# A change to a kernel

A Trainium2 kernel in Tile. Each change is traced through the code before it is run; then its result is given, and at the end why.

## The inputs

From the reference program:

~~~python
D_MODEL = 1024
BATCH = 1
SEQ = 256
DEPTH = 1
HEAD_DIM = 64
ATTN_GROUPS = ((128, 1), (512, 4), (2048, 16))
N_GROUPS = len(ATTN_GROUPS)
ATTN_HEADS_PER_GROUP = 4
ATTN_GROUP_WIDTH = ATTN_HEADS_PER_GROUP * HEAD_DIM
Q_BLOCK = 128
ROPE_THETA = 10000.0
RWKV_HEADS = 8
RWKV_WIDTH = RWKV_HEADS * HEAD_DIM
DECAY_LORA = 32
ICLR_LORA = 32
GATE_LORA = 96
RWKV_GN_EPS = 64e-5
D_FF = 4 * D_MODEL
PLE_DIM = 256
NORM_EPS = 1e-6
ATTN_QKV_COLS = 3 * N_GROUPS * ATTN_GROUP_WIDTH
RWKV_SPLITS = (RWKV_WIDTH, 2 * RWKV_WIDTH, 3 * RWKV_WIDTH,
               3 * RWKV_WIDTH + DECAY_LORA, 3 * RWKV_WIDTH + DECAY_LORA + ICLR_LORA)
RWKV_COLS = 3 * RWKV_WIDTH + DECAY_LORA + ICLR_LORA + GATE_LORA
GATE_COLS = 2 * D_MODEL
IN_COLS = ATTN_QKV_COLS + RWKV_COLS + GATE_COLS
SB_HEADS = 4
DSA_HEADS = 4
NSA_HEADS = 4
BRANCH_WIDTH = 4 * HEAD_DIM
IDX_HEADS = 4
IDX_DIM = 64
DSA_TOPK = 256
CMP_LEN = 32
CMP_STRIDE = 16
CMP_HIDDEN = 128
SEL_LEN = 64
SEL_TOPN = 16
WINDOW = 512
def setup_inputs(seed=0):
    out = dict(first_inputs(seed))
    for name, value in second_inputs(seed + 1).items():
        if name != "x":
            out[name + "_2"] = value
    return out
def setup_inputs(seed=0):
    import zlib
    import numpy as np
    out = dict(_drawn_inputs(seed))
    spreads = {}
    factors = {'rwkv_k_k': 6.16,
     'rwkv_k_a': 3.393,
     'rwkv_ln_w': 3.925,
     'rwkv_ln_b': 4.059,
     'mix_post_norm': 3.843,
     'ffn_pre_norm': 4.05,
     'ffn_post_norm': 4.598,
     'ple_post_norm': 4.829,
     'norm_mix_2': 3.307,
     'cmp_pos_k_2': 8.0,
     'cmp_w1_k_2': 3.588,
     'cmp_w2_k_2': 3.198,
     'cmp_pos_v_2': 6.583,
     'norm_mem_q_2': 8.0,
     'norm_mem_kv_2': 8.0,
     'norm_ffn_2': 2.813}
    for name, (base, spread) in spreads.items():
        noise = np.random.default_rng([zlib.crc32(name.encode()), seed]).standard_normal(out[name].shape)
        drawn = base * np.exp(spread * noise) if base else spread * noise
        out[name] = __import__('jax').numpy.asarray(drawn.astype(out[name].dtype))
    for name, factor in factors.items():
        out[name] = (out[name] * factor).astype(out[name].dtype)
    return out
~~~

## The kernel

This version passes the check below. Parts that the changes do not touch are left out, as marked.

~~~python
import math
from contextlib import ExitStack
import numpy as np
import concourse.bass as bass
import concourse.tile as tile
from concourse import mybir
from concourse._compat import with_exitstack
F32 = mybir.dt.float32
F32R = mybir.dt.float32r
I32 = mybir.dt.int32
AF = mybir.ActivationFunctionType
# ... lines 12 to 19 stand in the diff
NEG = -1e30
DECAY = math.exp(-0.5)
# ... lines 22 to 25 left out
_POFF = {}
# ... lines 27 to 30 left out
NPAR = _o
# ... lines 32 to 54 left out
    groups = []
    for window, dil in ((128, 1), (512, 4), (2048, 16)):
        groups.append((k <= q) & (q - k <= window) & ((q - k) % dil == 0))
    add = lambda ok: np.where(ok, 0.0, NEG)
# ... lines 59 to 77 left out
    cs, sn = np.cos(ang), np.sin(ang)
# ... lines 79 to 88 left out
class Kern:
    def __init__(self, ctx, tc, I, out, dbg=None):
        self.ctx, self.tc, self.nc, self.I, self.out, self.dbg = ctx, tc, tc.nc, I, out, dbg or {}
        nc = self.nc
        pool = lambda name, bufs, **k: ctx.enter_context(tc.tile_pool(name=name, bufs=bufs, reuse_waits="tile", **k))
        self.cp = pool("const", 1)
        self.wr = pool("wraw", 4)
        self.wp = [(pool("wh", 4), pool("wl", 4))]
        self.wi = 0
        self.sm = pool("small", 4)
        self.sm0 = self.sm
        self.sm1 = pool("small1", 2)
# ... lines 101 to 110 stand in the diff
        self.streams = {n: (tp("pw_" + n, b), self.sm0 if n == "w" else self.sm1)
                        for n, b in streams.items()}
        self.stream(next(iter(streams)))
# ... lines 114 to 124 stand in the diff
        return self.cst[name]
    def p(self, name, k=0):
        o = _POFF[name] + k
        return self.par[:, o:o + 1]
    def dump(self, name, ap, dst=None):
# ... lines 130 to 143 stand in the diff
                nc.sync.dma_start(raw[:, :, off:off + src.shape[1]], src[k0 * P:(k0 + n) * P, :].rearrange("(k p) c -> p k c", p=P))
            nc.scalar.copy(h, raw)
            nc.vector.tensor_tensor(l, raw, h.bitcast(F32), op=ALU.subtract)
            res += [(h[:, k, :], l[:, k, :]) for k in range(n)]
        return res
# ... lines 149 to 152 left out
    def ksteps(nk, cw):
        step = max(1, min(nk, 1024 // cw))
# ... lines 155 to 157 left out
    def mm_b(self, ps, m, xh, xl, k, w, cs, cw, first, last):
        mm = self.nc.tensor.matmul
        h = xh[:, m, k, :]
        l = xl[:, m, k, :]
        mm(ps, h, w[0][:, cs:cs + cw], start=first, stop=False)
        mm(ps, h, w[1][:, cs:cs + cw], start=False, stop=False)
        mm(ps, l, w[0][:, cs:cs + cw], start=False, stop=last)
    def mm_a(self, ps, xh, xl, k, w, cs, first, last):
        mm = self.nc.tensor.matmul
        h = w[0][:, cs:cs + P]
        l = w[1][:, cs:cs + P]
# ... lines 169 to 185 stand in the diff
        cw = sum(n for _, n in pieces)
        starts = list(range(0, cw, P)) if starts is None else starts
        pool, tag = (self.pw, "w") if work else (self.pa, "acc")
        banks = [pool.tile([P, 2, 256], F32, name="acca", tag=tag) for _ in range((len(starts) + 1) // 2)]
        step = self.ksteps(nk, cw)
        for k0 in range(0, nk, step):
            srcs, o = [], 0
            for c0, n in pieces:
                srcs.append((w[k0 * P:(k0 + step) * P, c0:c0 + n], o))
                o += n
            ws = self.wload(srcs, step, cw)
            for i, cs in enumerate(starts):
                for k in range(step):
                    self.mm_a(banks[i // 2][:, i % 2, :], xh, xl, k0 + k, ws[k], cs, k0 + k == 0 and i % 2 == 0,
                              k0 + k == nk - 1 and (i % 2 == 1 or i == len(starts) - 1))
        for i in range(len(starts)):
            consume(i, banks[i // 2][:, i % 2, :])
    def rsqrt(self, ms, n, mul, add, floor=None):
        nc = self.nc
        v, h, t, y = (self.sm.tile([P, 8], F32, name=f"rs{i}", tag=f"rs{i}")[:, :n] for i in range(4))
        nc.vector.tensor_scalar(v, ms, float(mul), float(add), op0=ALU.mult, op1=ALU.add)
        nc.vector.tensor_scalar(y.bitcast(I32), v.bitcast(I32), 1, None, op0=ALU.logical_shift_right)
# ... lines 208 to 210 left out
        for _ in range(3):
            nc.vector.tensor_tensor(t, y, y, op=ALU.mult)
            nc.vector.tensor_tensor(t, t, h, op=ALU.mult)
            nc.vector.scalar_tensor_tensor(y, t, 1.5, y, op0=ALU.subtract, op1=ALU.mult)
        return y
# ... lines 216 to 238 stand in the diff
        return a if isinstance(a, list) else [a[:, 0:512], a[:, 512:1024]]
    def transposed(self, src, m, x, nk=8):
        nc = self.nc
        xh, xl = x
        for k0 in range(0, nk, 4):
# ... lines 244 to 253 stand in the diff
            xn = self.jk.tile([P, 512], F32, name="xn", tag="xn" + self.sn, bufs=2)
            if rstd is None:
                nc.vector.tensor_tensor(xn, s, g, op=ALU.mult)
            else:
                nc.vector.scalar_tensor_tensor(xn, s, rstd, g, op0=ALU.mult, op1=ALU.mult)
            self.transposed(xn, m, [t[:, :, 4 * c:4 * c + 4, :] for t in x], nk=4)
    def xtile(self, pool, name, nk=8):
        return tuple(pool.tile([P, 2, nk, P], F32R, name=name + e, tag=name + e) for e in "hl")
    @staticmethod
    def ktiles(x, sl):
        return [t[:, :, sl, :].rearrange("p m k t -> p k m t") for t in x]
    def bcast(self, pool, name, n, **kw):
        t = pool.tile([P, n], F32, name="bc_" + name, **(kw or dict(tag="bc_" + name)))
        ap = self.I[name]
        src = ap[0:1, :] if len(ap.shape) == 2 else ap.rearrange("(o n) -> o n", o=1)
        self.nc.gpsimd.dma_start(t, src.to_broadcast([P, n]))
        return t
    def softmax_rows(self, segs, dst, guard=False):
# ... lines 272 to 276 left out
        for i, (ps, mask) in enumerate(segs):
# ... lines 278 to 284 left out
        nc.scalar.activation(dst, dst, AF.Exp, bias=mx[:, 0:1], scale=-1.0, accum_out=den)
# ... lines 286 to 300 left out
        for dst, h0 in outs:
# ... lines 302 to 306 left out
    def attn4(self, ws, m, w, q, k, mask, v, t=""):
        nc = self.nc
        nk = w // P
        den = self.sm.tile([P, 4], F32, name="den4", tag="den4")
        e = ws.tile([P, 4, S], F32, name="e4", tag="e4" + t)
        for par in range(2):
# ... lines 313 to 351 left out
        nc.vector.scalar_tensor_tensor(dst, d, mu, zz, op0=ALU.mult, op1=ALU.add)
    def rwkv_lora(self, pl, x):
        nc = self.nc
        W = self.I["w_in"]
        base = 2304
        shifted = lambda dst, ps, mu: self.rwkv_shift(pl, dst, ps, mu)
        A = pl["a"]
        one = pl["one"]
# ... lines 360 to 365 left out
        nc.scalar.activation(TW[0:32, :], lA[0:32, :], AF.Tanh)
        SG = A.tile([P, S], F32, name="SG", tag="r")
        nc.scalar.activation(SG, lB, AF.Tanh, scale=0.5)
        nc.vector.tensor_scalar(SG, SG, 0.5, 0.5, op0=ALU.mult, op1=ALU.add)
# ... lines 370 to 381 stand in the diff
            ps = self.pw.tile([P, 512], F32, name="lwps", tag="w")
            nc.tensor.matmul(ps, TW[:, m * P:(m + 1) * P], w2, start=True, stop=True)
            nc.scalar.activation(lw[:, m, :], ps, AF.Tanh, scale=0.5)
# ... lines 385 to 389 left out
        pa = self.par[:, _POFF["a0"]:_POFF["a0"] + 4]
# ... lines 391 to 395 left out
    def rwkv_pair(self, pl, q, j, st, x):
        nc = self.nc
        A = pl["a"]
        B = pl["b"]
# ... lines 400 to 404 left out
        ps = self.pw.tile([P, S], F32, name="aps", tag="w")
        nc.tensor.matmul(ps, q["a2"][:, j * P:(j + 1) * P], q["lB"][0:32, :], start=True, stop=True)
        nc.scalar.activation(tha, ps, AF.Tanh, bias=hp[:, j:j + 1], scale=0.5)
# ... lines 408 to 411 left out
        nc.scalar.activation(sq, k, AF.Square, scale=self.p("k_k", j))
        ps = self.pw.tile([P, S], F32, name="ssps", tag="w")
# ... lines 414 to 417 left out
        nc.scalar.activation(rn, rn, AF.Exp, scale=-0.5)
# ... lines 419 to 445 left out
        wl = B.tile([P, 4], F32, name="wl", tag="wl4", bufs=2)
# ... lines 447 to 467 left out
            ps = self.pw.tile([P, 4, P], F32, name="gt", tag="w")
# ... lines 469 to 473 left out
        for src, dst, o in ((rava, AV, 1), (bks.rearrange("p c (s t) -> p c s t", t=64), BK, 0)):
# ... lines 475 to 482 left out
        for e in range(2):
            pr = slice(64 * e, 64 * e + 64)
            nc.gpsimd.tensor_copy(Nf[pr], GT[pr, :, e, 64:128])
        bd = st["bd"][0]
        bcast64 = lambda n: self.c(n)[:, None, :].to_broadcast([P, 4, 64])
        def blockdiag(dst, src, mask=None):
            ps = self.pw.tile([64, 4, P], F32, name="bdps", tag="w")
            for c in range(4):
                nc.tensor.transpose(ps[:, c, :], src[:, c, :], self.ident)
            for e in range(2):
# ... lines 493 to 498 stand in the diff
                nc.tensor.matmul(ps[:, c, :], lhs[:, c, :], rhs[:, c], start=True, stop=True)
            return ps
        BDN = blockdiag(bd[0], Nf)
        NY = B.tile([P, 4, 2, 64], F32, name="NY", tag="NY", bufs=3)
        nc.vector.tensor_tensor(NY[:, :, 0, :], Nf, bcast64("msk16"), op=ALU.mult)
# ... lines 504 to 517 stand in the diff
                NY2 = n
            else:
                ps = mm4(BD, NY2[:, :, 1, :], 64)
                Y = B.tile([P, 4, 64], F32, name="Y", tag="Y", bufs=2)
# ... lines 522 to 528 stand in the diff
            yield
            ps = mm4(BD, X, 64)
            Y2 = B.tile([P, 4, 64], F32, name="Y", tag="Y", bufs=2)
            nc.vector.tensor_tensor(Y2, Y, ps, op=ALU.add)
            Y = Y2
# ... lines 534 to 537 left out
        ps = self.pw.tile([P, 4, 64], F32, name="x0ps", tag="w")
# ... lines 539 to 543 left out
        ps = self.pw.tile([P, 4, 64], F32, name="abps", tag="w")
# ... lines 545 to 549 left out
        ps = self.pw.tile([P, 4, 64], F32, name="u0ps", tag="w")
# ... lines 551 to 556 left out
        halves = [slice(0, 64), slice(64, 128)]
# ... lines 558 to 563 left out
                ps = self.pw.tile([P, 64], F32, name="ups", tag="w")
# ... lines 565 to 588 left out
        T = pl["t"]
# ... lines 590 to 614 left out
        W = self.I["w_in"]
        qT = A["one"].tile([P, 6, S], F32, name="qT")
        kT = A["one"].tile([P, 6, S], F32, name="kT")
        v = A["one"].tile([P, 2, 768], F32, name="vtok")
# ... lines 619 to 637 left out
    def dilated_attention(self, A, qkv, x):
        nc = self.nc
        qT, kT, v = qkv
        for m in range(2):
            w = P * (m + 1)
            o = A["t"].tile([P, 4, 64], F32, name="oat", tag="oat")
            for h in range(4):
# ... lines 645 to 671 left out
                for i in range(n):
                    g, kt = i // (m + 1), i % (m + 1)
                    nc.tensor.matmul(ops, eT[:, i, :], v[:, kt, g * 256 + h * 64:g * 256 + h * 64 + 64], start=i == 0, stop=i == n - 1)
                nc.vector.reciprocal(den, den)
                nc.vector.tensor_scalar(o[:, h, :], ops, den, None, op0=ALU.mult)
# ... lines 677 to 754 stand in the diff
            ps = [[self.pa.tile([P, 512], F32, name="accf", tag="acc") for _ in range(2)] for _ in range(2)]
            for g in range(lead, ng):
                if len(todo) > 1:
                    out(*todo.pop(0))
                hl = hid()
                act(hp, x, w_in, g * width, nt, *hl)
                out(*todo.pop(0))
                todo.append((g, *hl))
                if g - lead < len(aside):
# ... lines 764 to 774 stand in the diff
        ws = [sum((load(k0, g * nt * P) for k0 in range(0, 8, 2)), []) for g in range(len(hid))]
        for m in range(2):
            for g, hl in enumerate(hid):
                ps = self.pa.tile([P, 512], F32, name="fb", tag="acc")
# ... lines 779 to 782 left out
    def act_relu2(self, hp, x, w, c0, nt, hh=None, hl=None):
# ... lines 784 to 793 left out
        for k0 in range(0, 8, 2):
# ... lines 795 to 798 left out
        for i, ps in enumerate(banks):
            q = fun(ps.rearrange("p a t -> p (a t)")).rearrange("p (a m t) -> p a m t", a=2, m=2)
            self.split(q, *self.ktiles((hh, hl), slice(2 * i, 2 * i + 2)))
    def act_swiglu(self, hp, x, w, c0, nt, hh=None, hl=None):
# ... lines 803 to 816 left out
        for k0 in range(0, 8, 2):
# ... lines 818 to 825 left out
    def right(self, name, bufs=1):
        return self.tc.tile_pool(name=name, bufs=bufs, side="right", reuse_waits="tile")
    def block1(self, R, U):
        nc, tc, I, h = self.nc, self.tc, self.I, self.h
        mk = lambda es, name, bufs: es.enter_context(tc.tile_pool(name=name, bufs=bufs, reuse_waits="tile"))
        with ExitStack() as es:
            up = mk(es, "u1", 1)
            uT = self.xtile(up, "uT")
            ep = ExitStack()
# ... lines 835 to 850 stand in the diff
                    y=pl["one"].tile([P, 2, 8, 64], F32, name="yt"),
                    S=[[pl["one"].tile([P, 2, 64], F32, name=f"S{a}{b}") for b in range(2)] for a in range(2)],
                    bd=[[pl["one"].tile([P, 4, P], F32, name=f"bd{a}{b}") for b in range(3)] for a in range(1)],
                )
# ... lines 855 to 861 stand in the diff
                while waiting or active:
                    if waiting and len(active) < 2 and (not active or locked is active[0]):
                        active.append(waiting.pop(0))
# ... lines 865 to 883 left out
                self.rwkv_out(pl, q, st, rT, [gb[:, 0, :], gb[:, 1, :]])
                self.stream("a")
                qkv = self.dilated_project(A, uT)
# ... lines 887 to 910 stand in the diff
            self.dump("h1", h[:, m], lambda d: d[m * P:(m + 1) * P, :])
            self.gained_T(h[:, m], m, xT, g_pre)
# ... lines 913 to 927 stand in the diff
                nc.scalar.mul(e0[:, m, c * 512:(c + 1) * 512], ps[c], 0.5)
        def fed(m, ps):
# ... lines 930 to 938 stand in the diff
                cs = slice(c * 512, (c + 1) * 512)
                t = up.tile([P, 512], F32, name="pg", tag="pg", bufs=4)
                nc.scalar.activation(t, ps[c], AF.Tanh, scale=0.5)
                nc.vector.scalar_tensor_tensor(t, t, 1.0, e0[:, m, cs], op0=ALU.add, op1=ALU.mult)
# ... lines 943 to 957 stand in the diff
        one, T = pl["one"], pl["t"]
        r = {}
        def t2(name, *shape):
            r[name] = one.tile([P, *shape], F32, name=name)
# ... lines 962 to 964 left out
        wi, gc = t2("wi", 2, 4), t2("gc", 2, 12)
# ... lines 966 to 989 left out
        def fd(m, ps):
# ... lines 991 to 994 left out
            self.rope(p4[:, :, 1, :], m, 2, T, [(t4[:, :, 0, :], 0), (t4[:, :, 1, :], 0)])
            nc.scalar.copy(vs[:, m, :], ps[:, 128:192])
            nc.scalar.copy(vw[:, m, :], ps[:, 256:320])
# ... lines 998 to 1004 stand in the diff
        qk = t2("qk", 4, S)
        self.lin_a(W, x, [(0, 512)], lambda i, ps: nc.scalar.copy(qk[:, i, :], ps))
# ... lines 1007 to 1015 left out
        self.transposed(of, m, x, nk=2)
    def dsa(self, pl, r, x):
        nc = self.nc
        T = pl["t"]
# ... lines 1020 to 1033 left out
                    nc.vector.scalar_tensor_tensor(sc, rel[:, i, :w], r["wi"][:, m, h:h + 1], prev, op0=ALU.mult, op1=ALU.add)
# ... lines 1035 to 1047 left out
    def compress(self, pl, kT, which):
        nc, I = self.nc, self.I
        T = pl["t"]
        w1 = T.tile([P, 2048], F32, name="cw1", tag="cw1").rearrange("p (i c) -> p i c", c=P)
        nc.scalar.dma_start(w1, I[f"cmp_w1_{which}_2"].rearrange("(i p) c -> p i c", p=P))
        wd = T.tile([P, 16, 15], F32, name="wd", tag="wd")
        o = _POFF["pos_" + which]
        for par in range(2):
            pr = self.half(par)
            src = kT[pr, :].rearrange("p (b i two) -> p two i b", i=8, two=2)[:, par]
# ... lines 1058 to 1068 stand in the diff
        nc.vector.tensor_tensor(t, t, x, op=ALU.mult)
        nc.scalar.activation(t, t, AF.Tanh, scale=math.sqrt(2.0 / math.pi))
        nc.vector.scalar_tensor_tensor(t, t, 1.0, x, op0=ALU.add, op1=ALU.mult)
        return t
    def nsa(self, pl, r, x):
        nc, I = self.nc, self.I
        one, T = pl["one"], pl["t"]
# ... lines 1076 to 1083 left out
        ps = self.pw.tile([P, 15], F32, name="kcps", tag="w")
# ... lines 1085 to 1087 left out
        ps = self.pw.tile([15, 64], F32, name="vcps", tag="w")
        nc.tensor.matmul(ps, g, w2v, start=True, stop=True)
# ... lines 1090 to 1133 left out
        T = pl["t"]
# ... lines 1135 to 1144 left out
        nc.scalar.activation(sp, sp, AF.Exp, scale=-1.0)
# ... lines 1146 to 1163 left out
    def add_to_h(self, m, ps, factor):
        for c in range(2):
            cs = slice(c * 512, (c + 1) * 512)
            self.nc.vector.scalar_tensor_tensor(self.h[:, m, cs], ps[c], factor, self.h[:, m, cs], op0=ALU.mult, op1=ALU.add)
    def block2(self, R, U):
        nc, tc, I, h = self.nc, self.tc, self.I, self.h
        mk = lambda es, name, bufs: es.enter_context(tc.tile_pool(name=name, bufs=bufs, reuse_waits="tile"))
        dumph = lambda n: [self.dump(n, h[:, m], lambda d: d[m * P:(m + 1) * P, :]) for m in range(2)]
        with ExitStack() as es:
            up = mk(es, "u2", 1)
            uT = self.uT2
            ep = ExitStack()
            self.psum(ep, 3, w=3, a=2)
            xa, xb, xc = (self.xtile(up, n, 2) for n in ("xa", "xb", "xc"))
# ... lines 1178 to 1195 stand in the diff
        self.psum(ep, 4, w=2, a=2)
        self.more_weights(R)
        self.jk = T = up = R.enter_context(self.right("d2"))
# ... lines 1199 to 1212 stand in the diff
                wts["o"] = sum((self.wload([(I["w_mem_o_2"][k * P:(k + 1) * P, :], 0)], 1, D) for k in range(2)), [])
            ps = self.pw.tile([P, 256], F32, name="mq", tag="w")
            for k in range(8):
                self.mm_b(ps, m, xT[0], xT[1], k, wts["q"][k], 0, 256, k == 0, k == 7)
# ... lines 1217 to 1228 left out
            for k in range(2):
                for c in range(2):
                    self.mm_b(ps[c], m, xo[0], xo[1], k, wts["o"][k], c * 512, 512, k == 0, k == 1)
# ... lines 1232 to 1250 stand in the diff
    for n, a in I.items():
        while len(a.shape) > 2 and a.shape[0] == 1:
# ... lines 1253 to 1259 stand in the diff
        K.block2(R, U)
_DIRECT = [
    "mix_pre_norm", "ffn_pre_norm", "norm_mix_2", "norm_mem_q_2", "norm_mem_kv_2", "norm_ffn_2", "x", "w_in", "rwkv_w0", "rwkv_w2", "rwkv_a2", "rwkv_g2", "rwkv_ln_w", "rwkv_ln_b",
# ... lines 1263 to 1266 left out
def prepare(inputs):
    g = {k: np.ascontiguousarray(v) for k, v in inputs.items()}
    a = {n: g[n] for n in _DIRECT}
    par = np.zeros((P, NPAR), np.float32)
# ... lines 1271 to 1282 left out
def kernel(**inputs):
# ... lines 1284 to 1287 left out
    I = {n: nc.dram_tensor(f"in_{n}_dram", a.shape, mybir.dt.from_np(a.dtype), kind="ExternalInput").ap() for n, a in arrays.items()}
# ... lines 1289 to 1293 left out
~~~

## The check

Each version is built for the chip and then run in the instruction-level simulator with its race detector on. The run must end, and the outputs must be finite and agree with the reference within bounds. A version can fail by a data race, a semaphore race, a deadlock, NaN or inf, wrong values, a read of memory that it has not written, or a refusal by the build. The simulator fills memory that was never written with NaN and refuses most reads of bytes that still belong to an earlier tile. Tile gives a tile its slot at its first write; tiles of one tag take their slots in the order in which the code first writes them, while other ready work may be reordered; a deadlock over slots is found when the kernel is built. The race detector takes semaphore waits and drains, with what follows from them, as order. Queue order serves between TensorE's matmuls and transposes, except in the row-tile case below; on another engine it does not order a compute instruction's write after an earlier compute instruction's read, whatever the distance. It also counts as data races, when nothing orders them, two engines on one PSUM bank and 32-partition quadrant, reads included; two matmuls from different row tiles of one tiling mode into one bank and quadrant; and two Pool instructions in which different Q7 cores both read or both write the same 16 partitions, the cores being counted from each operand's start partition. A wait on an engine's compute instruction covers its earlier compute instructions. Most reads of SBUF or PSUM bytes last written under another tensor's name are refused, padding included.

## Change 1, to the kernel above

~~~diff
--- before.py
+++ after.py
@@ -12,8 +12,6 @@
 ALU = mybir.AluOpType
 AX = mybir.AxisListType
 PSUM = bass.MemoryType.PSUM
-GW = 512
-SK1, SK2, SK3, SK4, SK5, L1, L2 = 6, 1, 7, 5, 2, 2, 2
 P = 128
 S = 256
 D = 1024
@@ -101,10 +99,12 @@
         self.hp = pool("resid", 1)
         self.h = self.hp.tile([P, 2, D], F32, name="h")
         self.cst = {}
-        self.consts(self.cp, "all")
+        for m in range(2):
+            for c in range(2):
+                nc.sync.dma_start(self.h[:, m, c * 512:(c + 1) * 512], I["x"][m * P:(m + 1) * P, c * 512:(c + 1) * 512])
+        self.consts(self.cp, "all", nc.sync)
+        self.ident = self.c("ident")
         self.par = self.cp.tile([P, NPAR], F32, name="par")
-        nc.scalar.dma_start(self.par, I["par"])
-        self.ident = self.c("ident")
     def psum(self, es, acc, **streams):
         tp = lambda n, b: es.enter_context(self.tc.tile_pool(name=n, bufs=b, space=PSUM, reuse_waits="tile"))
         self.pa = tp("pacc", acc)
@@ -114,11 +114,11 @@
     def stream(self, n):
         self.pw, self.sm = self.streams[n]
         self.sn = n
-    def consts(self, pool, which):
+    def consts(self, pool, which, queue):
         o = _COFF[_CSETS[which][0][0]]
         n = sum(w for _, w in _CSETS[which])
         t = pool.tile([P, n], F32, name="cst_" + which)
-        self.nc.scalar.dma_start(t, self.I["cst"][:, o:o + n])
+        queue.dma_start(t, self.I["cst"][:, o:o + n])
         for name, w in _CSETS[which]:
             self.cst[name] = t[:, _COFF[name] - o:_COFF[name] - o + w]
     def c(self, name):
@@ -130,14 +130,14 @@
         if name in self.dbg:
             d = self.dbg[name]
             self.nc.gpsimd.dma_start(d if dst is None else dst(d), ap)
-    def wload(self, srcs, kt, cols):
+    def wload(self, srcs, kt, cols, wp=None):
         nc = self.nc
         step = max(1, 1024 // cols)
         res = []
         for k0 in range(0, kt, step):
             n = min(step, kt - k0)
             self.wi += 1
-            wh, wl = self.wp[self.wi % len(self.wp)]
+            wh, wl = self.wp[self.wi % len(self.wp) if wp is None else wp]
             raw, h, l = (pool.tile([P, 1024], dt, name=nm, tag=nm)[:, :n * cols].rearrange("p (k c) -> p k c", k=n)
                          for pool, dt, nm in ((self.wr, F32, "wraw"), (wh, F32R, "wh"), (wl, F32R, "wl")))
             for src, off in srcs:
@@ -169,17 +169,22 @@
         mm(ps, h, xh[:, :, k, :], start=first, stop=False)
         mm(ps, h, xl[:, :, k, :], start=False, stop=False)
         mm(ps, l, xh[:, :, k, :], start=False, stop=last)
-    def lin_b(self, w, x, c0, cw, consume, nk=8, work=False):
+    def lin_b(self, w, x, c0, cw, consume, nk=8, work=False, mfirst=False):
         xh, xl = x
         pool, tag = (self.pw, "w") if work else (self.pa, "acc")
         ps = [pool.tile([P, 512], F32, name="accb", tag=tag)[:, :cw] for _ in range(2)]
         step = self.ksteps(nk, cw)
+        held = []
         for k0 in range(0, nk, step):
             ws = self.wload([(w[k0 * P:(k0 + step) * P, c0:c0 + cw], 0)], step, cw)
             for m in range(2):
                 for k in range(step):
-                    self.mm_b(ps[m], m, xh, xl, k0 + k, ws[k], 0, cw, k0 + k == 0, k0 + k == nk - 1)
+                    t = (ps[m], m, xh, xl, k0 + k, ws[k], 0, cw, k0 + k == 0, k0 + k == nk - 1)
+                    held.append(t) if m and mfirst else self.mm_b(*t)
         for m in range(2):
+            if m:
+                for t in held:
+                    self.mm_b(*t)
             consume(m, ps[m])
     def lin_a(self, w, x, pieces, consume, nk=8, starts=None, work=False):
         xh, xl = x
@@ -216,23 +221,28 @@
     def split(self, src, h, l):
         self.nc.scalar.copy(h, src)
         self.nc.vector.tensor_tensor(l, src, h.bitcast(F32), op=ALU.subtract)
-    def mean_sq(self, srcs, scale=None, eps=1e-6):
+    def mean_sq(self, srcs, scale=None, eps=1e-6, E=None):
         nc = self.nc
         acc = self.sm.tile([P, 2], F32, name="ssq", tag="ssq")
         for i, s in enumerate(srcs):
-            junk = self.jk.tile([P, 512], F32, name="junk", tag="junk" + self.sn, bufs=2)
+            junk = self.jk.tile([P, 512], F32, name="junk", tag="junk" + self.sn)
             nc.scalar.activation(junk, s, AF.Square, scale=1.0 / 32 if scale is None else scale, accum_out=acc[:, i:i + 1])
         v = self.sm.tile([P, 1], F32, name="msq", tag="msq")
-        nc.vector.scalar_tensor_tensor(v, acc[:, 0:1], float(eps), acc[:, 1:2], op0=ALU.add, op1=ALU.add)
+        (E or nc.vector).tensor_scalar(v, acc[:, 0:1], acc[:, 1:2], float(eps), op0=ALU.add, op1=ALU.add)
         return v
-    def rsqrt1(self, v):
-        nc = self.nc
-        h, t, y = (self.sm.tile([P, 1], F32, name=f"rq{i}", tag=f"rq{i}") for i in range(3))
-        nc.vector.tensor_scalar(y.bitcast(I32), v.bitcast(I32), -0.5, float(0x5F3759DF - 2 ** 31), op0=ALU.mult, op1=ALU.add)
-        nc.vector.tensor_scalar(h, v, 0.5, None, op0=ALU.mult)
+    def rsqrt1(self, v, E=None):
+        E = E or self.nc.vector
+        h, t, y = (self.sm.tile([P, 2], F32, name=f"rq{i}", tag=f"rq{i}")[:, :v.shape[1]] for i in range(3))
+        E.tensor_scalar(y.bitcast(I32), v.bitcast(I32), -0.5, float(0x5F3759DF - 2 ** 31), op0=ALU.mult, op1=ALU.add)
+        E.tensor_scalar(h, v, 0.5, None, op0=ALU.mult)
         for _ in range(3):
-            nc.vector.scalar_tensor_tensor(t, y, h, y, op0=ALU.mult, op1=ALU.mult)
-            nc.vector.scalar_tensor_tensor(y, t, 1.5, y, op0=ALU.subtract, op1=ALU.mult)
+            if v.shape[1] == 1:
+                E.tensor_scalar(t, y, y, h, op0=ALU.mult, op1=ALU.mult)
+                E.tensor_scalar(y, t, 1.5, y, op0=ALU.subtract, op1=ALU.mult)
+            else:
+                E.tensor_tensor(t, y, h, op=ALU.mult)
+                E.tensor_tensor(t, t, y, op=ALU.mult)
+                E.scalar_tensor_tensor(y, t, 1.5, y, op0=ALU.subtract, op1=ALU.mult)
         return y
     @staticmethod
     def halves(a):
@@ -244,10 +254,17 @@
             w = min(4, nk - k0)
             ps = self.pw.tile([P, 4, P], F32, name="tps", tag="w")
             for k in range(w):
-                nc.tensor.transpose(ps[:, k, :], src[:, (k0 + k) * P:(k0 + k + 1) * P], self.ident)
+                s = src[:, (k0 + k) * P:(k0 + k + 1) * P]
+                nc.tensor.transpose(ps[:, k, :], s, self.ident)
             self.split(ps[:, :w, :], xh[:, m, k0:k0 + w, :], xl[:, m, k0:k0 + w, :])
-    def norm_T(self, src, m, x, gain):
-        self.gained_T(src, m, x, gain, self.rsqrt1(self.mean_sq(self.halves(src))))
+    def norm_T(self, src, m, x, gain, E=None):
+        self.gained_T(src, m, x, gain, self.rsqrt1(self.mean_sq(self.halves(src)), E))
+    def gained(self, src, gain, tag=None):
+        res = []
+        for s, g in zip(self.halves(src), self.halves(gain)):
+            res.append(self.jk.tile([P, 512], F32, name="xg", tag=tag or "xg" + self.sn, bufs=2))
+            self.nc.vector.tensor_tensor(res[-1], s, g, op=ALU.mult)
+        return res
     def gained_T(self, src, m, x, gain, rstd=None):
         nc = self.nc
         for c, (s, g) in enumerate(zip(self.halves(src), self.halves(gain))):
@@ -370,12 +387,12 @@
         wg = pl["b"].tile([P, 2, 512], F32, name="wg", tag="GT", bufs=2)
         w2, g2 = wg[0:64, 0, :], wg[:, 1, :]
         nc.gpsimd.memset(w2[32:64, :], 0.0)
-        nc.gpsimd.dma_start(w2[0:32, :], self.I["rwkv_w2"])
-        nc.gpsimd.dma_start(w2[32:33, :], self.I["rwkv_w0"])
+        nc.sync.dma_start(w2[0:32, :], self.I["rwkv_w2"])
+        nc.sync.dma_start(w2[32:33, :], self.I["rwkv_w0"])
         a2 = one.tile([32, 512], F32, name="a2")
-        nc.gpsimd.dma_start(a2, self.I["rwkv_a2"])
+        nc.sync.dma_start(a2, self.I["rwkv_a2"])
         nc.gpsimd.memset(g2[0:32, :], 0.0)
-        nc.gpsimd.dma_start(g2[32:128, :], self.I["rwkv_g2"])
+        nc.sync.dma_start(g2[32:128, :], self.I["rwkv_g2"])
         lw = self.h[:, 0, :].rearrange("p (m c) -> p m c", m=2)
         g = self.h[:, 1, :].rearrange("p (m c) -> p m c", m=2)
         for m in range(2):
@@ -493,6 +510,11 @@
                 pr = slice(64 * e, 64 * e + 64)
                 nc.scalar.copy(dst[pr, :, pr], ps[:, :, pr])
             return dst
+        def blockdiag32(dst, src):
+            for e in range(2):
+                pr = slice(64 * e, 64 * e + 64)
+                nc.vector.transpose(dst[pr, :, pr], src[pr])
+            return dst
         def mm4(lhs, rhs, w):
             ps = self.pw.tile([P, 4, w], F32, name="t_ps", tag="w")
             for c in range(4):
@@ -504,14 +526,15 @@
         nc.vector.tensor_tensor(NY[:, :, 1, :], NY[:, :, 0, :], bcast64("id2"), op=ALU.add)
         nc.vector.tensor_tensor(bd[1], bd[0], self.c("msk16t")[:, None, :].to_broadcast([P, 4, P]), op=ALU.mult)
         ps = mm4(bd[1], NY[:, :, 0, :], 64)
+        BD = blockdiag32(bd[2], ps)
         NY2 = B.tile([P, 4, 2, 64], F32, name="NY", tag="NY", bufs=3)
-        nc.vector.tensor_copy(NY2[:, :, 0, :], ps)
+        nc.scalar.copy(NY2[:, :, 0, :], ps)
         nc.gpsimd.tensor_copy(NY2[:, :, 1, :], NY[:, :, 1, :])
         for step in range(3):
             yield
-            BD = blockdiag(bd[2 - step % 2], NY2[:, :, 0, :])
             if step < 2:
                 ps = mm4(BD, NY2.rearrange("p c s t -> p c (s t)"), P)
+                BD = blockdiag32(bd[1 + step % 2], ps[:, :, 0:64])
                 n = B.tile([P, 4, 2, 64], F32, name="NY", tag="NY", bufs=3)
                 nc.scalar.copy(n[:, :, 0, :], ps[:, :, 0:64])
                 nc.vector.tensor_tensor(n[:, :, 1, :], NY2[:, :, 1, :], ps[:, :, 64:128], op=ALU.add)
@@ -522,7 +545,7 @@
                 nc.vector.tensor_tensor(Y, NY2[:, :, 1, :], ps, op=ALU.add)
         for mask, b in (("mskE", 1), ("mskF", 2)):
             yield
-            BD = blockdiag(bd[b], Y)
+            BD = blockdiag32(bd[b], Y)
             ps = mm4(BDN, Y, 64)
             X = B.tile([P, 4, 64], F32, name="X", tag="X")
             nc.vector.tensor_tensor(X, ps, bcast64(mask), op=ALU.mult)
@@ -677,78 +700,86 @@
             of = o.rearrange("p h d -> p (h d)")
             self.dump("o_attn", of, lambda d: d[m * P:(m + 1) * P, :])
             self.transposed(of, m, x, nk=2)
-    def post_norm_add(self, pieces, m, gain, h, scale=None, eps=1e-6):
-        nc = self.nc
-        y = self.rsqrt1(self.mean_sq(pieces, scale and scale[1], eps))
+    def post_norm_add(self, pieces, m, gain, h, scale=None, eps=1e-6, E=None):
+        nc = self.nc
+        t = self.gained(pieces, gain)
+        y = self.rsqrt1(self.mean_sq(pieces, scale and scale[1], eps), E)
         if scale:
             nc.vector.tensor_tensor(y, y, scale[0], op=ALU.mult)
-        for i, s in enumerate(pieces):
-            cs = slice(i * 512, (i + 1) * 512)
-            t = self.jk.tile([P, 512], F32, name="pn", tag="pn", bufs=2)
-            nc.vector.scalar_tensor_tensor(t, s, y, gain[:, cs], op0=ALU.mult, op1=ALU.mult)
-            nc.vector.tensor_tensor(h[:, m, cs], t, h[:, m, cs], op=ALU.add)
-    def lin_b2(self, w, x, consume, nk=8, skew=0, fill=None, work=False):
+        for i in range(2):
+            hs = h[:, m, i * 512:(i + 1) * 512]
+            nc.vector.scalar_tensor_tensor(hs, t[i], y, hs, op0=ALU.mult, op1=ALU.add)
+    def lin_b2(self, w, x, consume, nk=8, skew=0, fill=None, work=False, first=None):
         xh, xl = x
         pool, tag = (self.pw, "w") if work else (self.pa, "acc")
         ps = [[pool.tile([P, 512], F32, name="accw", tag=tag) for _ in range(2)] for _ in range(2)]
-        def mul(m, k, w):
+        def mul(m, ks):
             for c in range(2):
-                self.mm_b(ps[m][c], m, xh, xl, k, w, c * 512, 512, k == 0, k == nk - 1)
-        held = []
+                for k, wk in ks:
+                    self.mm_b(ps[m][c], m, xh, xl, k, wk, c * 512, 512, k == 0, k == nk - 1)
+        held, last = [], []
         for k in range(nk):
-            wk, = self.wload([(w[k * P:(k + 1) * P, :], 0)], 1, D)
-            mul(0, k, wk)
+            kw = (k, *self.wload([(w[k * P:(k + 1) * P, :], 0)], 1, D))
+            if k < nk - 3:
+                mul(0, [kw])
+            else:
+                last.append(kw)
             if k < nk - skew:
-                mul(1, k, wk)
+                mul(1, [kw])
             else:
-                held.append((k, wk))
+                held.append(kw)
+        mul(0, last)
+        if first is not None:
+            first()
         consume(0, ps[0])
         if fill is not None:
             fill()
-        for k, wk in held:
-            mul(1, k, wk)
+        mul(1, held)
         consume(1, ps[1])
-    def gates(self, g, w, x, c0, n):
-        for a in range(0, n, GW):
-            self.lin_a(w, x, [(c0 + a, GW)],
-                       lambda i, ps: self.nc.scalar.activation(g[:, a // P + i, :], ps, AF.Tanh, scale=0.5))
-        return g
-    def merge(self, pool, gate, ups, x):
-        nc = self.nc
-        for c2 in range(2):
-            acc = [None, None]
-            for b, (w, o, nk) in enumerate(ups):
-                ws = sum((self.wload([(w[k * P:(k + 2) * P, c2 * 512:(c2 + 1) * 512], 0)], 2, 512) for k in range(0, nk, 2)), [])
-                for e in range(2):
-                    ps = self.pa.tile([P, 2, S], F32, name="up", tag="acc")
-                    for i in range(2):
-                        for k in range(nk):
-                            self.mm_a(ps[:, i, :], o[0], o[1], k, ws[k], (2 * e + i) * P, k == 0, k == nk - 1)
-                    g = b * 8 + 4 * c2 + 2 * e
-                    t = pool.tile([P, 2, S], F32, name="mg", tag="mg", bufs=4)
-                    nc.vector.scalar_tensor_tensor(t, gate[:, g:g + 2, :], 1.0, ps, op0=ALU.add, op1=ALU.mult)
-                    if acc[e] is not None:
-                        nc.vector.tensor_tensor(t, t, acc[e], op=ALU.add)
-                    acc[e] = t
+    def gates(self, g, w, x, c0, groups):
+        for a in groups:
+            self.lin_a(w, x, [(c0 + 512 * a, 512)],
+                       lambda i, ps: self.nc.scalar.activation(g[:, 4 * a + i, :], ps, AF.Tanh, scale=0.5))
+    def merge(self, pool, gate, ups, x, c2):
+        nc = self.nc
+        acc = [None, None]
+        for b, (w, o, nk) in enumerate(ups):
+            ws = sum((self.wload([(w[k * P:(k + 2) * P, c2 * 512:(c2 + 1) * 512], 0)], 2, 512, 1) for k in range(0, nk, 2)), [])
             for e in range(2):
-                sl = slice(4 * c2 + 2 * e, 4 * c2 + 2 * e + 2)
-                self.split(acc[e].rearrange("p k (m t) -> p k m t", m=2), *self.ktiles(x, sl))
+                ps = self.pw.tile([P, 2, S], F32, name="up", tag="w")
+                for i in range(2):
+                    for k in range(nk):
+                        self.mm_a(ps[:, i, :], o[0], o[1], k, ws[k], (2 * e + i) * P, k == 0, k == nk - 1)
+                g = b * 8 + 4 * c2 + 2 * e
+                t = pool.tile([P, 2, S], F32, name="mg", tag="mg", bufs=4)
+                nc.vector.scalar_tensor_tensor(t, gate[:, g:g + 2, :], 1.0, ps, op0=ALU.add, op1=ALU.mult)
+                if acc[e] is not None:
+                    nc.vector.tensor_tensor(t, t, acc[e], op=ALU.add)
+                acc[e] = t
+        for e in range(2):
+            sl = slice(4 * c2 + 2 * e, 4 * c2 + 2 * e + 2)
+            self.split(acc[e].rearrange("p k (m t) -> p k m t", m=2), *self.ktiles(x, sl))
     def ffn(self, x, w_in, w_out, nh, act, consume, width, lead=1, skew=1, fill=None, aside=()):
         nt = width // P
         ng = nh // width
-        def mul(m, k, h, l, i, w):
+        def mul(m, ks):
             for c in range(2):
-                self.mm_b(ps[m][c], m, h, l, i, w, c * 512, 512, k == 0, k == nh // P - 1)
-        held = []
+                for k, h, l, i, w in ks:
+                    self.mm_b(ps[m][c], m, h, l, i, w, c * 512, 512, k == 0, k == nh // P - 1)
+        held, last = [], []
         def out(g, hh, hl):
             for i in range(nt):
                 k = g * nt + i
                 wk, = self.wload([(w_out[k * P:(k + 1) * P, :], 0)], 1, D)
-                mul(0, k, hh, hl, i, wk)
+                t = (k, hh, hl, i, wk)
+                if k < nh // P - 3:
+                    mul(0, [t])
+                else:
+                    last.append(t)
                 if g < ng - skew:
-                    mul(1, k, hh, hl, i, wk)
+                    mul(1, [t])
                 else:
-                    held.append((k, hh, hl, i, wk))
+                    held.append(t)
         with self.right("hid", 2) as hp:
             hid = lambda: self.xtile(hp, "hid", nt)
             todo = self.first_widths(hp, x, w_in, nt, act, [hid() for _ in range(lead)])
@@ -764,11 +795,11 @@
                     aside[g - lead]()
             for a in todo:
                 out(*a)
+            mul(0, last)
             consume(0, ps[0])
             if fill is not None:
                 fill()
-            for a in held:
-                mul(1, *a)
+            mul(1, held)
             consume(1, ps[1])
     def first_widths(self, hp, x, w, nt, act, hid):
         load, fun = act(hp, x, w, 0, nt)
@@ -835,16 +866,27 @@
             self.psum(ep, 3, w=3, a=2)
             with ExitStack() as e2:
                 self.jk = mk(e2, "jk", 1)
-                for m in range(2):
-                    nc.sync.dma_start(h[:, m, :], I["x"][m * P:(m + 1) * P, :])
-                g0 = self.bcast(self.jk, "mix_pre_norm", D)
-                for m in range(2):
-                    self.norm_T(h[:, m, :], m, uT, g0)
+                row = self.jk.tile([1, D + P], F32, name="grow")
+                nc.gpsimd.memset(row[:, D:], 1.0)
+                nc.scalar.dma_start(row[:, :D], I["mix_pre_norm"])
+                g0 = [self.pa.tile([P, 512], F32, name="g0", tag="acc") for _ in range(2)]
+                for c in range(2):
+                    nc.tensor.matmul(g0[c], row[:, D:], row[:, c * 512:(c + 1) * 512], start=True, stop=True)
+                xn = []
+                for m, E in enumerate((nc.vector, nc.gpsimd)):
+                    rstd = self.rsqrt1(self.mean_sq(self.halves(h[:, m, :]), E=E), E)
+                    for c in range(2):
+                        xn.append(self.jk.tile([P, 512], F32, name="xn", tag="xn0", bufs=4))
+                        nc.vector.scalar_tensor_tensor(xn[-1], h[:, m, c * 512:(c + 1) * 512], rstd, g0[c], op0=ALU.mult, op1=ALU.mult)
+                for i, t in enumerate(xn):
+                    c = 4 * (i % 2)
+                    self.transposed(t, i // 2, [u[:, :, c:c + 4, :] for u in uT], nk=4)
             oT = self.xtile(up, "oaT", 2)
             rT = self.xtile(up, "orT", 4)
             with ExitStack() as e2:
                 pl = {"one": mk(e2, "rw1", 1), "a": mk(e2, "rwa", 1), "b": mk(e2, "rwb", 1)}
-                self.consts(pl["one"], "rwkv")
+                nc.gpsimd.dma_start(self.par, I["par"])
+                self.consts(pl["one"], "rwkv", nc.sync)
                 st = dict(
                     bonus=pl["one"].tile([P, 2, 8], F32, name="bonus"),
                     v=pl["one"].tile([P, 2, 512], F32, name="vt2"),
@@ -855,7 +897,7 @@
                 for t in st["bd"][0] + st["S"][0] + st["S"][1]:
                     nc.gpsimd.memset(t, 0.0)
                 A = {"one": mk(e2, "at1", 1), "t": mk(e2, "att", 1)}
-                self.consts(A["one"], "dil")
+                self.consts(A["one"], "dil", nc.sync)
                 q = self.rwkv_lora(pl, uT)
                 waiting = [self.rwkv_pair(pl, q, j, st, uT) for j in range(4)]
                 active, locked, blocked = [], None, set()
@@ -887,24 +929,31 @@
                 self.dilated_attention(A, qkv, oT)
                 self.stream("w")
             g1 = mk(es, "g1", 1)
-            gate = self.gates(g1.tile([P, 16, S], F32, name="gate1"), I["w_in"], uT, 4000, 2 * D)
+            gate = g1.tile([P, 16, S], F32, name="gate1")
+            order = [0, 2, 1, 3]
+            self.gates(gate, I["w_in"], uT, 4000, order[:3])
             self.more_weights(R)
             xT = self.xtile(R.enter_context(self.right("xt")), "xT")
-            self.merge(g1, gate, [(I["w_attn_up"], oT, 2), (I["w_rwkv_up"], rT, 4)], xT)
+            ups = [(I["w_attn_up"], oT, 2), (I["w_rwkv_up"], rT, 4)]
+            self.merge(g1, gate, ups, xT, 0)
+            self.gates(gate, I["w_in"], uT, 4000, order[3:])
+            self.merge(g1, gate, ups, xT, 1)
             ep.close()
         self.psum(R, 4, w=4)
         self.jk = up = R.enter_context(self.right("d1"))
         nc.scalar.dma_start(h, I["x"].rearrange("(m p) d -> p m d", p=P))
-        kv = mk(self.ctx, "kv", 1)
-        self.mem = [kv.tile([P, 2, S], F32, name=n) for n in ("kmT", "vm")]
+        kv = mk(self.V, "kv", 1)
+        self.memT = memT = self.xtile(kv, "memT")
+        self.kT = kv.tile([P, 2, S], F32, name="kmT")
         self.uT2 = self.xtile(mk(U, "u20", 1), "uT2")
         gain = lambda n: self.bcast(up, n, D, tag="gain", bufs=3)
         g_post, g_pre, gmem = (gain(n) for n in ("mix_post_norm", "ffn_pre_norm", "norm_mem_kv_2"))
         pT = self.xtile(up, "pT", 2)
         pin = up.tile([P, 512], F32, name="pin", tag="pg", bufs=4).rearrange("p (m d) -> p m d", m=2)
         nc.scalar.dma_start(pin, I["p"].rearrange("(m p) d -> p m d", p=P))
-        for m in range(2):
-            self.transposed(pin[:, m], m, pT, nk=2)
+        def p_T():
+            for m in range(2):
+                self.transposed(pin[:, m], m, pT, nk=2)
         scales = [tuple(up.tile([P, 1], F32, name=f"sc{m}{i}") for i in range(2)) for m in range(2)]
         def mixed(m, ps):
             self.post_norm_add(ps, m, g_post, h, eps=4e-6)
@@ -913,15 +962,13 @@
             c, c32 = scales[m]
             nc.vector.reciprocal(c, self.mean_sq(self.halves(h[:, m])))
             nc.vector.tensor_scalar(c32, c, 1.0 / 32, None, op0=ALU.mult)
-        self.lin_b2(I["w_out"], xT, mixed, skew=SK1)
+        self.lin_b2(I["w_out"], xT, mixed, skew=6)
         e0 = up.tile([P, 2, D], F32, name="e0")
-        memT = self.xtile(up, "memT")
         def mem_norm(m):
             t = [up.tile([P, 512], F32, name="mem", tag="pg", bufs=4) for _ in range(2)]
             for c in range(2):
                 nc.scalar.dma_start(t[c], I["mem_2"][m * P:(m + 1) * P, c * 512:(c + 1) * 512])
             self.norm_T(t, m, memT, gmem)
-        kT, vm = self.mem
         g_fed, g_ple, g_two = (gain(n) for n in ("ffn_post_norm", "ple_post_norm", "norm_mix_2"))
         def half(m, ps):
             for c in range(2):
@@ -930,9 +977,9 @@
             self.post_norm_add(ps, m, g_fed, h, scales[m])
             self.dump("h2", h[:, m], lambda d: d[m * P:(m + 1) * P, :])
             self.transposed(h[:, m], m, xT)
-        self.ffn(xT, I["w_ff_in"], I["w_ff_out"], 4 * D, self.act_relu2, fed, 512, L1, SK2,
+        self.ffn(xT, I["w_ff_in"], I["w_ff_out"], 4 * D, self.act_relu2, fed, 512, 2, 1,
                  lambda: self.lin_b2(I["w_ple"], pT, half, nk=2, work=True),
-                 [lambda: None, lambda: mem_norm(0), lambda: mem_norm(1)])
+                 [p_T, lambda: mem_norm(0), lambda: mem_norm(1)])
         def gated(m, ps):
             pieces = []
             for c in range(2):
@@ -943,15 +990,9 @@
                 pieces.append(t)
             self.post_norm_add(pieces, m, g_ple, h)
             self.dump("h3", h[:, m], lambda d: d[m * P:(m + 1) * P, :])
-            self.norm_T(h[:, m], m, self.uT2, g_two)
-        self.lin_b2(I["w_ple_gate"], xT, gated, skew=SK3)
-        self.lin_a(I["w_mem_kv_2"], memT, [(0, 256)], lambda i, ps: nc.scalar.copy(kT[:, i, :], ps))
-        ws = sum((self.wload([(I["w_mem_kv_2"][k * P:(k + 4) * P, 256:512], 0)], 4, 256) for k in (0, 4)), [])
-        ps = self.pa.tile([P, 2, 256], F32, name="mv", tag="acc")
-        for m in range(2):
-            for k in range(8):
-                self.mm_b(ps[:, m, :], m, *memT, k, ws[k], 0, 256, k == 0, k == 7)
-        nc.scalar.copy(vm, ps)
+            self.norm_T(h[:, m], m, self.uT2, g_two, (nc.vector, nc.gpsimd)[m])
+        self.lin_b2(I["w_ple_gate"], xT, gated, skew=7)
+        self.lin_a(I["w_mem_kv_2"], memT, [(0, 256)], lambda i, ps: nc.scalar.copy(self.kT[:, i, :], ps))
     def columns2(self, pl, x):
         nc, I = self.nc, self.I
         W = I["w_in_2"]
@@ -998,7 +1039,7 @@
             nc.scalar.activation(gc[:, m, :], ps[:, 320:332], AF.Tanh, scale=0.5)
             nc.vector.tensor_scalar(gc[:, m, :], gc[:, m, :], 0.5, 0.5, op0=ALU.mult, op1=ALU.add)
             tr(t, dT, m, 3)
-        self.lin_b(W, x, 1024, 452, fb)
+        self.lin_b(W, x, 1024, 452, fb, mfirst=True)
         self.lin_b(W, x, 512, 512, fa)
         self.lin_b(W, x, 1476, 320, fc)
         self.lin_b(W, x, 1796, 332, fd)
@@ -1058,11 +1099,15 @@
             for half in range(2):
                 pos = self.par[pr, o + 8 * half:o + 8 * half + 8]
                 nc.vector.tensor_tensor(wd[pr, 8 * half:8 * half + 8, :], src[:, :, half:half + 15], pos[:, :, None].to_broadcast([64, 8, 15]), op=ALU.add)
-        ps = self.pw.tile([P, 15], F32, name="hps", tag="w")
+        ps = self.pw.tile([15, P], F32, name="hps", tag="w")
         for i in range(16):
-            nc.tensor.matmul(ps, w1[:, i, :], wd[:, i, :], start=i == 0, stop=i == 15)
+            nc.tensor.matmul(ps, wd[:, i, :], w1[:, i, :], start=i == 0, stop=i == 15)
+        xs = T.tile([15, P], F32, name="gxs", tag="gxs")
+        nc.scalar.copy(xs, ps)
         x = T.tile([P, 15], F32, name="gx", tag="gx")
         t = T.tile([P, 15], F32, name="gt", tag="gt")
+        ps = self.pw.tile([P, 15], F32, name="hpt", tag="w")
+        nc.tensor.transpose(ps, xs, self.ident[0:15, 0:15])
         nc.vector.tensor_copy(x, ps)
         nc.vector.tensor_tensor(t, x, x, op=ALU.mult)
         nc.vector.tensor_scalar(t, t, 0.044715, 1.0, op0=ALU.mult, op1=ALU.add)
@@ -1178,18 +1223,22 @@
             gt = up.tile([P, 24, S], F32, name="gate2")
             with ExitStack() as e2:
                 pl = {"one": mk(e2, "m21", 1), "t": mk(e2, "m2t", 1)}
-                self.consts(pl["one"], "two")
+                self.consts(pl["one"], "two", nc.scalar)
                 r = self.columns2(pl, uT)
                 self.dsa(pl, r, xb)
                 self.stream("a")
                 self.nsa(pl, r, xc)
                 self.stick(pl, r, xa)
                 self.stream("w")
-                gate = self.gates(gt, I["w_in_2"], uT, 2128, 3 * D)
+                order = [0, 2, 4, 1, 3, 5]
+                self.gates(gt, I["w_in_2"], uT, 2128, order[:4])
             gp = mk(es, "g2", 1)
             self.more_weights(R)
             xT = self.xtile(R.enter_context(self.right("xt2")), "xT2")
-            self.merge(gp, gate, [(I["w_up_2"][b], o, 2) for b, o in enumerate((xa, xb, xc))], xT)
+            ups = [(I["w_up_2"][b], o, 2) for b, o in enumerate((xa, xb, xc))]
+            self.merge(gp, gt, ups, xT, 0)
+            self.gates(gt, I["w_in_2"], uT, 2128, order[4:])
+            self.merge(gp, gt, ups, xT, 1)
             ep.close()
         U.close()
         ep = ExitStack()
@@ -1199,14 +1248,25 @@
         gq, gf, gain = (self.bcast(up, n, D, tag="gain", bufs=2) for n in ("norm_mem_q_2", "norm_ffn_2", "norm_final_2"))
         qT = up.tile([P, 2, S], F32, name="qmT")
         xo = self.xtile(up, "xo", 2)
-        kT, vm = self.mem
+        kT, vm = self.kT, up.tile([P, 2, S], F32, name="vm")
         wts = {}
+        def memory():
+            with tc.high_priority(offset=-200):
+                self.stream("a")
+                memory1()
+        def memory1():
+            ws = sum((self.wload([(I["w_mem_kv_2"][k * P:(k + 4) * P, 256:512], 0)], 4, 256) for k in (0, 4)), [])
+            ps = self.pw.tile([P, 2, 256], F32, name="mv", tag="w")
+            for m in range(2):
+                for k in range(8):
+                    self.mm_b(ps[:, m, :], m, *self.memT, k, ws[k], 0, 256, k == 0, k == 7)
+            nc.scalar.copy(vm, ps)
         def mixed(m, ps):
             self.stream("wa"[m])
             qs = slice(m * P, (m + 1) * P)
             self.add_to_h(m, ps, 0.5)
             self.dump("h4", h[:, m], lambda d: d[m * P:(m + 1) * P, :])
-            rstd = self.rsqrt1(self.mean_sq(self.halves(h[:, m])))
+            rstd = self.rsqrt1(self.mean_sq(self.halves(h[:, m])), (nc.gpsimd, nc.vector)[m])
             self.gained_T(h[:, m], m, xT, gq)
             if m == 0:
                 wts["q"] = sum((self.wload([(I["w_mem_q_2"][k * P:(k + 4) * P, :], 0)], 4, 256) for k in (0, 4)), [])
@@ -1232,19 +1292,20 @@
             self.add_to_h(m, ps, 1.0)
             self.dump("h5", h[:, m], lambda d: d[m * P:(m + 1) * P, :])
             self.norm_T(h[:, m], m, xT, gf)
-        self.lin_b2(I["w_out_2"], xT, mixed, skew=SK4)
+        self.lin_b2(I["w_out_2"], xT, mixed, skew=4, first=memory)
         ep.close()
+        self.V.close()
         self.psum(R, 4, w=4)
         def fed(m, ps):
             self.add_to_h(m, ps, 0.5)
             self.dump("h6", h[:, m], lambda d: d[m * P:(m + 1) * P, :])
+            o = self.gained(h[:, m], gain, "xn" + "wa"[m])
             rstd = self.rsqrt1(self.mean_sq(self.halves(h[:, m])))
+            nc.scalar.activation(o[0], o[0], AF.Copy, scale=rstd)
+            nc.vector.tensor_scalar(o[1], o[1], rstd, None, op0=ALU.mult)
             for c in range(2):
-                cs = slice(c * 512, (c + 1) * 512)
-                o = up.tile([P, 512], F32, name="fin", tag="xn" + "wa"[m], bufs=2)
-                nc.vector.scalar_tensor_tensor(o, h[:, m, cs], rstd, gain[:, cs], op0=ALU.mult, op1=ALU.mult)
-                (nc.sync, nc.scalar)[c].dma_start(self.out[m * P:(m + 1) * P, cs], o)
-        self.ffn(xT, I["w_ffn_in_2"], I["w_ffn_out_2"], 2816, self.act_swiglu, fed, 256, L2, SK5)
+                (nc.sync, nc.scalar)[c].dma_start(self.out[m * P:(m + 1) * P, c * 512:(c + 1) * 512], o[c])
+        self.ffn(xT, I["w_ffn_in_2"], I["w_ffn_out_2"], 2816, self.act_swiglu, fed, 256, 2, 2)
 @with_exitstack
 def tile_kernel(ctx, tc, I, out, dbg=None):
     I = dict(I)
@@ -1253,7 +1314,7 @@
             a = a[0]
         I[n] = a
     K = Kern(ctx, tc, I, out, dbg)
-    U = ExitStack()
+    U, K.V = ExitStack(), ExitStack()
     with ExitStack() as R:
         K.block1(R, U)
     with ExitStack() as R:
~~~

### Trace

Step 1, hunks in order.
- Constants `GW`, `SK*`, `L*` go. `x` goes into `h` in the constructor, `ident` is taken earlier, and the load of `par` leaves the constructor.
- `consts` takes a queue; `wload` takes a pool index.
- `lin_b` gains `mfirst`. `mean_sq` and `rsqrt1` gain an engine and a new op form, and `junk` drops to one buffer.
- `gained` is new. The lora loads move to the sync queue.
- `blockdiag32` uses the Vector transpose into `bd[1]`, `bd[2]`.
- `post_norm_add`, `lin_b2`, `gates`, `merge` and `ffn` are reordered.
- Block 1 opens with a matmul broadcast of the gain into PSUM. `memT` moves to pool `kv` on `V`. `p_T` runs as an aside.
- `compress` swaps operands and adds a transpose. Block 2 computes `vm` in `memory`. The final norm uses `gained`.

Step 2, constructor. Does anything read `par` before `nc.gpsimd.dma_start(self.par, I["par"])`? The opening norm reads `h`, `row`, `g0` and `ident` only. The first printed `par` readers are in `rwkv_lora`, called after the load. `h` is filled by four sync DMAs of 512 columns, covering [128, 2, 1024].

Step 3, gain broadcast. `row` is [1, 1152]: columns 1024..1151 come from the memset and 0..1023 from the DMA. The matmul has K=1, M=128, N=512, one bank per `g0[c]`, and 2 of the 3 `acc` slots are taken. `scalar_tensor_tensor(xn, h, rstd, g0[c])` has one PSUM tensor input, which is within VectorE's limit of one. Four `xn` tiles are live and `bufs=4`. The DMA source needs 1024 elements; the input's shape is not printed, though `rwkv_w0` is loaded the same way into [1, 512].

Step 4, `rsqrt1`. For v = 1.0 the bits are 1065353216, and -0.5 times that minus 550020641 gives -1082697249, the bit pattern of a guess near -1. One trip gives t = y·y·h, then (t - 1.5)·y, which flips the sign. Three trips end positive. The magnitude fits int32 and the fp32 rounding is small. On Pool every operand is a [128, 1] SBUF tile starting at partition 0, so each core works on its own 16 partitions. The scalars `y` and `h` are both fp32. The two-column branch is not reached by a printed caller. `mean_sq` adds acc0 + acc1 + eps, as before.

Step 5, `blockdiag32`. The Trainium skill, on VectorE's transpose paths, says it transposes 32×32 blocks, never a full 64×64. Is that enough? Before the loop, `ps = mm4(bd[1], NY[:, :, 0, :], 64)` is N16 squared, where N16 carries `msk16`, so it is nonzero only in 16×16 diagonal blocks. Every such block sits inside a diagonal 32×32 block, so the block transpose equals the full one and the off-diagonal blocks are exact zeros. Step 0 multiplies with `bd[2]` and writes the transpose of N^4 to `bd[1]`; step 1 multiplies with `bd[1]` and writes N^8 to `bd[2]`; step 2 multiplies with `bd[2]`. No buffer is overwritten while its own product still needs it. For `mskE`, Y is 16-block diagonal. If `mskE` fills only within 32-blocks, as its place before F suggests, Y is 32-block diagonal at `mskF`, still sufficient. The mask definition is left out.
The cross halves of `bd[2]` stay zero from the memset; `bd[1]` there is a product with zero. ScalarE and VectorE both read the `ps` bank; Tile serialises same-bank accesses within a tensor. The fp32 source lies in PSUM and the output in SBUF.

Step 6, pair interleaving. `bd[2]` is now written before the first `yield` of the loop. `bd[0]` and `bd[1]` are already written in that same segment, so exclusive use of the set must start before it; the lock lines are left out.

Step 7, `lin_b(..., 452, fb, mfirst=True)`. Step is 1024 // 452 = 2, so four loads of one tile. All four stay held for m=1, and a pool has four slots. No fifth load comes before the held matmuls, and those need nothing but `ps[1]`, one of the 3 `acc` slots, which they take at their first write. There is no slot cycle.

Step 8, `lin_b2`. With nk=8 and skew=7: k=0 runs for both m, k=1..4 for m=0, and k=5,6,7 go to `last`; `held` has k=1..7. `last` is a subset of `held`, so no more slots are kept than before. With nk=2 and skew=0, m=1 runs k=0 and 1 at once, then m=0 runs both with start at k=0 and stop at k=1. Order c outer, k inner keeps each bank's first matmul first.

Step 9, `ffn`. First call: 32 k-tiles, `last` is k=29..31, all in held group 7. Final call: 22 k-tiles, `last` is k=19,20,21, inside held groups 9 and 10, whose two hidden tiles match the pool's 2 buffers. Each sum covers every k once.

Step 10, gates and merge. Block 1, c2=0 reads gate tiles 0..3 and 8..11, groups 0 and 2, both in `order[:3]` = 0, 2, 1. c2=1 reads 4..7 and 12..15; group 3 is filled between. Block 2 first reads groups 0, 2, 4, then 1, 3, 5, with 3 and 5 filled between. `self.wp[1]` is used after `more_weights(R)`. At most two loads are made per branch. The `up` tile takes one bank from `w` of 3; its two groups finish one after the other, so the second start harms no open sum.

Step 11, `pin` and `pg`. `pin` holds one of four `pg` slots; `mem_norm` takes two, then two more, so the last needs one of the earlier ones free. Aside 0 is `p_T`, issued before either, and asides run at g=2,3,4 of 8. `pT` is therefore ready before `fill`.

Step 12, `memory`. At this point k=4..7 are held. Then come two loads for `mv`, two for q, two for o: ten against twelve slots. The mv weights need only `memT` and an `a` bank, both available, so they are released without needing o's load. No cycle. `vm` is written before the attention in `mixed` reads it. `V.close()` follows the last use of `kT` and `memT`, and `U` closed before it, which keeps stack order.

Step 13, space. `kv` goes from 4 KiB to 16 + 2 = 18 KiB through the first half of block 2, while `d1` loses 16 KiB. The block 2 total cannot be formed from the printed lines.

Step 14, `compress`. `wd[:, i, :]` [128, 15] stationary and `w1` [128, 128] moving give [15, 128]. The copy to `xs` and transpose with `ident[0:15, 0:15]` give [128, 15], as the old product. All of `xs` is written first.

Step 15, final norm. `gained` fills two tiles of `xnw` or `xna`, bufs 2, each scaled in place by `rstd`, one on ScalarE, one on VectorE, then stored. `post_norm_add` computes (piece·gain)·y + h, the old value up to rounding.

Step 16, weighing. No fault has been found. The riskiest new access is the 32×32 transpose out of PSUM; it is closed by `nc.vector.tensor_tensor(NY[:, :, 0, :], Nf, bcast64("msk16"), op=ALU.mult)`, which confines the data to diagonal blocks. What remains is the unseen space total in block 2 and builder acceptance of the 3-D transpose. The forecast is a pass.

Verdict before the run: it passes the check (chance of passing: 77 in 100).

### Result

The version passed the check.

## Why change 1 passed

A near version was refused by the build:

~~~text
ValueError: I-136: Engine Pool is invalid for TensorScalarPtr instruction. Must be DVE. A scalar_tensor_tensor runs only on the Vector engine (DVE), and the compiler refuses the program. Use nc.vector.scalar_tensor_tensor
  line 1349, in kernel: tile_kernel(tc, I, out)
  line 1316, in tile_kernel: K.block1(R, U)
  line 874, in block1: rstd = self.rsqrt1(self.mean_sq(self.halves(h[:, m, :]), E=E), E)
  line 229, in mean_sq: (E or nc.vector).scalar_tensor_tensor(v, acc[:, 0:1], float(eps), acc[:, 1:2], op0=ALU.add, op1=ALU.add)
~~~

From that version to this one:

~~~diff
--- before.py
+++ after.py
@@ -93,4 +93,5 @@
         self.wr = pool("wraw", 4)
         self.wp = [(pool("wh", 4), pool("wl", 4))]
+        self.wi = 0
         self.sm = pool("small", 4)
         self.sm0 = self.sm
@@ -136,5 +137,6 @@
         for k0 in range(0, kt, step):
             n = min(step, kt - k0)
-            wh, wl = self.wp[0 if wp is None else wp]
+            self.wi += 1
+            wh, wl = self.wp[self.wi % len(self.wp) if wp is None else wp]
             raw, h, l = (pool.tile([P, 1024], dt, name=nm, tag=nm)[:, :n * cols].rearrange("p (k c) -> p k c", k=n)
                          for pool, dt, nm in ((self.wr, F32, "wraw"), (wh, F32R, "wh"), (wl, F32R, "wl")))
@@ -227,5 +229,5 @@
             nc.scalar.activation(junk, s, AF.Square, scale=1.0 / 32 if scale is None else scale, accum_out=acc[:, i:i + 1])
         v = self.sm.tile([P, 1], F32, name="msq", tag="msq")
-        (E or nc.vector).scalar_tensor_tensor(v, acc[:, 0:1], float(eps), acc[:, 1:2], op0=ALU.add, op1=ALU.add)
+        (E or nc.vector).tensor_scalar(v, acc[:, 0:1], acc[:, 1:2], float(eps), op0=ALU.add, op1=ALU.add)
         return v
     def rsqrt1(self, v, E=None):
@@ -236,9 +238,10 @@
         for _ in range(3):
             if v.shape[1] == 1:
-                E.scalar_tensor_tensor(t, y, h, y, op0=ALU.mult, op1=ALU.mult)
+                E.tensor_scalar(t, y, y, h, op0=ALU.mult, op1=ALU.mult)
+                E.tensor_scalar(y, t, 1.5, y, op0=ALU.subtract, op1=ALU.mult)
             else:
                 E.tensor_tensor(t, y, h, op=ALU.mult)
                 E.tensor_tensor(t, t, y, op=ALU.mult)
-            E.scalar_tensor_tensor(y, t, 1.5, y, op0=ALU.subtract, op1=ALU.mult)
+                E.scalar_tensor_tensor(y, t, 1.5, y, op0=ALU.subtract, op1=ALU.mult)
         return y
     @staticmethod
~~~

The place most easily broken is the statistics chain moved to Pool: `for m, E in enumerate((nc.vector, nc.gpsimd))` sends `mean_sq` and `rsqrt1` there for m = 1. `gated` sends `rsqrt1` to Pool for m = 1 and block 2's `mixed` for m = 0.

The near version issued `(E or nc.vector).scalar_tensor_tensor(v, ...)` on that engine. The message states the rule: a scalar_tensor_tensor runs only on DVE. The build stopped at the `mean_sq` call; the two calls in `rsqrt1` had the same form.

This version writes `(E or nc.vector).tensor_scalar(v, acc[:, 0:1], acc[:, 1:2], float(eps), ...)`. In the one-column branch it writes `E.tensor_scalar(t, y, y, h, ...)` and `E.tensor_scalar(y, t, 1.5, y, ...)`. Since every operand is one column wide, the second tensor can be a per-partition scalar. The arithmetic stays but for the order of two roundings: (acc0 + eps) + acc1 becomes (acc0 + acc1) + eps, and (y·h)·y becomes (y·y)·h. (t − 1.5)·y is unchanged.

The remaining `E.scalar_tensor_tensor` stands under `else`, for two columns, and every printed caller passes a `[P, 1]` value. In the kernel before the change these calls were written on `nc.vector`, which protected them.

The 32×32 transposes of the powers hold because `msk16` confines the data before the squaring. The one at `mskF` also rests on what `mskE` lets through, and that mask's definition is left out.

On a chip. No chip run of this version is shown, and a pass in the simulator leaves that open.

The trace in hindsight. The forecast was right. Step 4 comes nearest to the deciding place: it works out the seed −1082697249, the sign after three trips, the Pool operands' partitions and the unreached two-column branch. It does not ask whether each instruction form is allowed on Pool, which is what the near version failed on, and step 16 ranks the transpose highest instead. The run settles the doubts left open: builder acceptance of the 3-D transpose in step 16, the lock lines in step 6 and the block 2 space in step 13. Steps 5, 6, 12 and 13 rested partly on left-out lines or a guess, as did step 3 on the unprinted input shape.

To carry over. When a change passes an engine as a parameter into a helper, check every instruction form in each reachable branch against that engine; on Pool a `scalar_tensor_tensor` is refused, while `tensor_scalar` with one-column pointer scalars was accepted here.
